# A change to a kernel

A Trainium2 kernel in raw Bass. Each change is traced through the code before it is run; then its result is given, and at the end why.

## The inputs

From the reference program:

~~~python
D_MODEL = 1024
BATCH = 1
SEQ = 256
DEPTH = 1
GRID_W = 64
CTX_LEN = 256
MLA_HEADS = 8
MLA_Q_RANK = 256
MLA_KV_RANK = 256
MLA_NOPE = 64
MLA_ROPE = 32
MLA_V = 64
MLA_SCALE = (MLA_NOPE + MLA_ROPE) ** -0.5
Q_BLOCK = 128
RET_HEADS = 4
RET_DK = 128
RET_DV = 128
RET_CHUNK = 128
D_FF = 2816
CONV_WIDTH = 3
ROPE_BASE = 10000.0
EPS = 1e-6
MLA_WIDTH = MLA_HEADS * MLA_V
RET_WIDTH = RET_HEADS * RET_DV
MIX_WIDTH = MLA_WIDTH + RET_WIDTH
IN_SIZES = (MLA_Q_RANK, MLA_KV_RANK, MLA_ROPE, RET_HEADS * RET_DK, RET_HEADS * RET_DK, RET_WIDTH, RET_WIDTH)
IN_SPLITS = tuple(int(v) for v in np.cumsum(IN_SIZES)[:-1])
IN_COLS = int(sum(IN_SIZES))
CHUNK = 64
D_MIX = D_MODEL
SWA_HEAD_DIM = 64
SWA_HEADS = (D_MIX // 2) // SWA_HEAD_DIM
SWA_KV_HEADS = 2
SWA_WIDTH = SWA_HEADS * SWA_HEAD_DIM
SWA_KV_WIDTH = SWA_KV_HEADS * SWA_HEAD_DIM
WINDOW = 128
WINDOW_CHUNKS = WINDOW // CHUNK
HGRN_HEAD_DIM = 128
HGRN_WIDTH = D_MIX - SWA_WIDTH
D_IN = sum(IN_SIZES_2)
MEM_LEN = 256
def setup_inputs(seed=0):
    out = dict(first_inputs(seed))
    for name, value in second_inputs(seed + 1).items():
        if name != "x":
            out[name + "_2"] = value
    return out
def setup_inputs(seed=0):
    import zlib
    import numpy as np
    out = dict(_drawn_inputs(seed))
    spreads = {}
    factors = {'g_norm1': 7.161,
     'g_q': 8.0,
     'g_kv': 8.0,
     'g_ret': 8.0,
     'g_norm2': 6.408,
     'conv_b': 6.005,
     'sinks_2': 64.0,
     'hgrn_lb_2': 5.966}
    for name, (base, spread) in spreads.items():
        noise = np.random.default_rng([zlib.crc32(name.encode()), seed]).standard_normal(out[name].shape)
        drawn = base * np.exp(spread * noise) if base else spread * noise
        out[name] = __import__('jax').numpy.asarray(drawn.astype(out[name].dtype))
    for name, factor in factors.items():
        out[name] = (out[name] * factor).astype(out[name].dtype)
    return out
~~~

## The kernel

This version passes the check below. Parts that the changes do not touch are left out, as marked.

~~~python
import math
from contextlib import ExitStack
import concourse.bass as bass
import numpy as np
from concourse import mybir
F32 = mybir.dt.float32
F32R = mybir.dt.float32r
U32 = mybir.dt.uint32
ALU = mybir.AluOpType
ACT = mybir.ActivationFunctionType
AX_X = mybir.AxisListType.X
P = 128
# ... lines 13 to 33 left out
UNIT = 1024
NRAW = 6
NSPLIT = 3
# ... lines 37 to 39 left out
C_RCOS = C_ONES + 128
# ... lines 41 to 53 left out
def constants():
# ... lines 55 to 69 left out
    full = np.concatenate([r, r, q, q], axis=1)
    c[:, C_MCOS:C_MSIN] = np.cos(full).reshape(T, P, ROPE).transpose(1, 0, 2).reshape(P, -1)
    c[:, C_MSIN:C_WEXP] = np.sin(full).reshape(T, P, ROPE).transpose(1, 0, 2).reshape(P, -1)
# ... lines 73 to 86 left out
        at = C_SWA + t * P
# ... lines 88 to 92 left out
VEC = {}
# ... lines 94 to 104 left out
        _at += _n
SUMMED = (4, 5, 6, 7, 8, 9, 10, 11)
# ... lines 107 to 117 stand in the diff
    out = []
    def add(name, kind, matrix, c0, cols, kt=KD, nk=2):
        out.append((name, kind, kt, nk, cols, [(0, cols, matrix, c0)]))
    def ada(ps):
        for p in ps:
            add(f"ada{p}", "sum" if p in SUMMED else "direct", a["w_ada"], 512 * p, 512)
    ada((0, 2, 1, 3))
    add("cq", "rows", a["w_in"], 0, 256, nk=4)
    add("rq", "rows", a["w_in"], 544, 512)
    add("ckvpe", "rows", a["w_in"], 256, 256 + ROPE)
    add("rk", "rows", a["w_in"], 544 + 512, 512)
    add("rv", "rows", a["w_in"], 544 + 1024, 512)
    add("rg", "rows", a["w_in"], 544 + 1536, 512)
# ... lines 131 to 134 left out
    ada(SUMMED)
    for p in range(2):
        add(f"wout{p}", "rows", a["w_out"], 512 * p, 512)
    add("wk0", "cols", a["wk_x_2"], 0, 512)
    for p in range(NFF):
        w = a["w_up"]
        out.append((f"up{p}", "cols", KD, 2, 512, [(0, 256, w, 256 * p), (256, 256, w, FF + 256 * p)]))
# ... lines 142 to 144 left out
    add("wk1", "cols", a["wk_x_2"], 512, 512)
    add("fh", "cols", w, 1280, 512)
    add("qa", "cols", w, 0, 512)
    add("qh", "cols", w, 768, 512)
    add("kva", "kva", w, 512, 256, nk=4)
# ... lines 150 to 155 left out
    for p in range(2):
        add(f"wq{p}", "cols", a["wq_x_2"], 512 * p, 512)
# ... lines 158 to 165 left out
NORMS = [("x1", D, 1), ("ctx", D, 1), ("cq", 256, 1), ("ckv", 256, 1), ("ckvc", 256, 1), ("mem", D, 1),
         ("x2", D, 2), ("final", D, 4), ("mixpost", D, 2), ("xpre", D, 1), ("xpost", D, 2), ("ffnpre", D, 1),
         ("ffnpost", D, 2)]
WIDTH = {name: w for name, w, _ in NORMS}
PARTS = {name: n for name, _, n in NORMS}
SUMS_BEFORE, _sums = {}, 0
for _name, _, _n in NORMS:
    SUMS_BEFORE[_name] = _sums
    _sums += T * _n
POWS = ["x1", "ctx", "cq", "ckv", "ckvc", "mem", "ret", "x2", "final", "hgrn",
        "mixpost0", "mixpost1", "xpre", "xpost0", "xpost1", "ffnpre", "ffnpost0", "ffnpost1"]
POW = {name: n for n, name in enumerate(POWS)}
SLOT_NAMES = [name for name in POWS if name[-1] != "1" or name == "x1"]
SLOT = {name: n for n, name in enumerate(SLOT_NAMES)}
POW_COLS = {**{f"{name}{t}": 1 for name in ("mixpost", "xpost", "ffnpost") for t in range(T)}, "ret": 8, "hgrn": 8, "final": 4}
ROUNDS = ([("mla", t, h) for t in range(T) for h in range(MLA_H)]
# ... lines 182 to 186 left out
UNSCALED = ("xpre", "ffnpre")
SHIFTED = ("x1", "ctx", "x2")
SHARED = ("x1", "ctx")
GAIN_OF = {"mem": "g_mem_2", "cq": "g_q", "ckv": "g_kv", "ckvc": "g_kv", "mix": "g_mix_pre_2",
           "xpre": "g_x_pre_2", "ffnpre": "g_ffn_pre_2"}
MLA_PANELS = (6, 7, 8, 9)
FILLERS = {"mla": tuple(f"ada{p}" for p in MLA_PANELS), "swa": ("ih", "gh", "wv0"), "x": ()}
# ... lines 194 to 201 left out
def copied_by_dve(kind, n):
    return kind != "mla" and n % 2 == 1
# ... lines 204 to 210 stand in the diff
    per = 2 if kind == "x" else 8
    return (kind, t, h // per), h % per, h % per == per - 1
def build(nc, a, const, out):
    panels = plan_panels(a)
    units, units_of, summed, direct = [], {name: [] for name, *_ in panels}, [], []
    def add_unit(name, k0, nk, cols, sources, kind):
        units_of[name].append(len(units))
        units.append((name, k0, nk, cols, sources))
        summed.append(kind == "sum")
        direct.append(kind == "direct")
    sums = [(name, k0, nk, cols, sources, kind) for p in SUMMED for name, kind, kt, nk, cols, sources in panels
            if name == f"ada{p}" for k0 in range(0, kt, nk)]
    for name, kind, kt, nk, cols, sources in panels:
        if kind == "sum":
            continue
        for n, k0 in enumerate(LATE_FIRST.get(name, range(0, kt, nk))):
            for other, m in EARLIER.get((name, n), ()):
                _, kind_, _, nk_, cols_, sources_ = next(x for x in panels if x[0] == other)
                add_unit(other, m * nk_, nk_, cols_, sources_, kind_)
            if any((name, n) in early for early in EARLIER.values()):
                continue
            add_unit(name, k0, nk, cols, sources, kind)
            for _ in range(SUMS_BESIDE.get((name, n), 0)):
                add_unit(*sums.pop(0))
    assert not sums
    last_unit = {name: us[-1] for name, us in units_of.items()}
    first_unit = {name: us[0] for name, us in units_of.items()}
    split_units = [u for u in range(len(units)) if not summed[u] and not direct[u]]
    split_of = {u: n for n, u in enumerate(split_units)}
    ends = set(last_unit.values())
# ... lines 241 to 250 stand in the diff
    with ExitStack() as ctx:
        base = (nc.sbuf_base + 63) // 64 * 64
        at = [base]
        top = [0]
        def sb(name, shape, dt=F32):
            nbytes = (int(np.prod(shape[1:])) * 4 + 31) // 32 * 32
            t = nc.alloc_sbuf_tensor_at(name, shape, dt, offset=at[0])
            at[0] += nbytes
            top[0] = max(top[0], at[0])
            return t
        w_hi = [sb(f"w_hi{i}", [P, UNIT], F32R) for i in range(NSPLIT)]
        w_lo = [sb(f"w_lo{i}", [P, UNIT], F32R) for i in range(NSPLIT)]
# ... lines 263 to 268 stand in the diff
        c_parts_at = at[0]
        c_cols = sb("c_cols", [P, KD, 32])
        at[0] = c_parts_at
# ... lines 272 to 285 left out
        hcT_lo = sb("hcT_lo", [P, KD, TOK], F32R)
# ... lines 287 to 292 stand in the diff
        xi_f = sb("xi_f", [P, RH, TOK])
        assert at[0] <= after_hc
        at[0] = after_hc
        rk_row = sb("rk_row", [P, T, 512])
        rq_row = sb("rq_row", [P, T, 512])
        rkf = sb("rkf", [P, T, 512])
        rkb = sb("rkb", [P, T, 512])
        rvc_row = sb("rvc_row", [P, T, 512])
        after_rows = at[0]
        at[0] = after_hc
# ... lines 303 to 306 left out
        at[0] = after_rows
# ... lines 308 to 312 left out
        at[0] = decay_at
        kT1 = sb("kT1", [P, MLA_H // 2, 2 * TOK])
        assert at[0] <= after_ret
        at[0] = after_ret
# ... lines 317 to 320 left out
        at[0] = h_at
# ... lines 322 to 324 left out
        at[0] = h_at
        kT0 = sb("kT0", [P, MLA_H // 2, 2 * TOK])
        kT = (kT0, kT1)
        at[0] = epoch + 4 * (C_END - C_E1 + 3 * D)
# ... lines 329 to 335 left out
        at[0] = epoch
# ... lines 337 to 359 left out
        at[0] = qs_at
        sxqT = sb("sxqT", [P, KD, TOK])
        at[0] = qs_at
        mix_row = sb("mix_row", [P, T, D])
        at[0] = end
# ... lines 365 to 367 left out
        at[0] = top[0]
# ... lines 369 to 374 stand in the diff
        cqT_hi = sb("cqT_hi", [P, 2, TOK], F32R)
        cqT_lo = sb("cqT_lo", [P, 2, TOK], F32R)
        at[0] = fbuf_at
        fbuf = sb("fbuf", [P, 2, 2, TOK])
        k0 = sb("k0", [P, C_RCOS])
        ident = k0[:, C_ID:C_ID + P]
        sel_col = k0[:, C_SEL:C_SEL + 4]
        ones = k0[:, C_ONES:C_ONES + P]
        vcol = [sb(f"vcol{g}", [P, sum(n for _, n in vs)]) for g, vs in enumerate(VEC_GROUPS)]
# ... lines 384 to 404 left out
        at[0] = prob_at
        rstate = sb("rstate", [P, 2, 512])
# ... lines 407 to 417 stand in the diff
        filled = [sem(f"filled{i}") for i in range(8)]
# ... lines 419 to 423 left out
        in_conv = sem("in_conv")
# ... lines 425 to 429 left out
        in_ctxx = sem("in_ctxx")
# ... lines 431 to 495 left out
        def multiplied(eng, i):
            group, _, last = group_of(ROUNDS[i])
# ... lines 498 to 511 left out
        def unit_view(t, u):
            _, _, nk, cols, _ = units[u]
            return t[:, 0:nk * cols]
# ... lines 515 to 587 left out
        def _(pe):
# ... lines 589 to 608 left out
            def halves_of_unit(u, nk):
                slot = split_of[u] % NSPLIT
                return (unit_view(w_hi[slot], u).rearrange("p (k n) -> p k n", k=nk),
                        unit_view(w_lo[slot], u).rearrange("p (k n) -> p k n", k=nk))
            def keep_busy(o, n):
                for _ in range(n):
                    pe.transpose(o, ident, ident)
            def panel(name, outs, step, before=None):
                _, kind, kt, nk, cols, _ = next(x for x in panels if x[0] == name)
# ... lines 618 to 697 left out
            def turn(name, wait_src=None, pairs=None, banks=None):
                src = turn_src(name)
                kt = next(x[1] for x in TURNS if x[0] == name)
                if name in UNSCALED:
                    pass
                elif wait_src is None:
                    rows_scaled(pe, name)
                else:
                    wait_src()
                if name in UNSCALED:
                    ps_ = list(pairs or range(kt // 2))
                    for p in ps_:
                        claim(("turn", name, p), banks[p % len(banks)] if banks else next_small())
                    for t in range(T):
                        if t:
                            keep_busy(ps(("turn", name, ps_[0]))[:, P:2 * P], BUSY.get(name, 0))
                        for p in ps_:
                            pe.wait_ge(res_ready, RES[BEFORE[name]] - 2 * T + 2 * t + p // 2 + 1)
                            o = ps(("turn", name, p))
                            for kk in range(2):
                                c = (kk * T + t) * P
                                ins = pe.transpose(o[:, c:c + P], src(t, 2 * p + kk), ident)
                            if t == T - 1:
                                fill(ins, ("turn", name, p))
                    return
                for p in pairs or range(kt // 2):
                    use = ("turn", name, p)
                    o = claim(use, banks[p % len(banks)] if banks else next_small())
                    for kk in range(2):
                        for t in range(T):
                            c = (kk * T + t) * P
                            ins = pe.transpose(o[:, c:c + P], src(t, 2 * p + kk), ident)
                    fill(ins, use)
            def turn_before(name):
                done = set()
                def before(k):
                    if k // 2 not in done:
                        done.add(k // 2)
# ... lines 736 to 738 left out
            def turn_vectors(g, b=None):
                n = vcol[g].shape[1]
                o = claim(("vec", g), next_small() if b is None else b)
# ... lines 742 to 745 left out
                else:
                    pe.wait_ge(in_conv, 16 * 4)
                fill(pe.transpose(o[:, 0:n], vrow[g][0:n, :], ident[0:n, 0:n]), ("vec", g))
# ... lines 749 to 756 stand in the diff
                        ins = pe.matmul(ps(use)[j:j + 32, 0:TOK], c_cols[:, k0 + kk, :],
                                        w[:, kk, half * TOK:(half + 1) * TOK],
                                        start=u == first_unit[name], stop=u == last_unit[name])
                if u == last_unit[name]:
                    fill(ins, use)
                else:
                    ins.then_inc(direct_used, 1)
            def sum_spread(p, b=None):
                use = ("spread", p)
                o = claim(use, next_small() if b is None else b)
                m = sum_of(p)
                pe.wait_ge(unit_ready, by_dve[last_unit[f"ada{p}"]])
# ... lines 769 to 774 left out
            def ada_spread(p, b):
                use = ("spread", p)
                o = claim(use, b)
                emptied(pe, (f"ada{p}", 0))
                for off in range(2):
                    ins = pe.matmul(o[:, 4 * off:4 * off + 4], ada_row(p)[:, off * P:(off + 1) * P], sel_col,
                                    start=True, stop=True)
                fill(ins, use)
            turn_vectors(0, 4)
            for p, b in ((0, 0), (2, 1), (1, 6), (3, 7)):
                claim((f"ada{p}", 0), b)
            idle = ps(("ada3", 0))[:, 0:P]
            keep_busy(idle, BUSY["start"])
            pe.wait_ge(csilu_ready, 3)
            for u in units_of["ada0"]:
                direct_unit(u)
                keep_busy(idle, BUSY["ada"])
            turn_vectors(1, 2)
            pe.wait_ge(in_sel, 16)
            ada_spread(0, 3)
# ... lines 795 to 822 stand in the diff
            turn("x1", None, range(3, 4), (6,))
            next(rq)
            next(rg)
            run(cq)
            run(rg)
# ... lines 828 to 834 stand in the diff
            run(ckvpe)
            rk = rows_steps("rk", hT_hi, hT_lo, None, cT, b=0)
            for _ in range(3):
                next(rk)
            turn("mem")
            run(rk)
            rv = rows_steps("rv", hT_hi, hT_lo, None, cT, b=4)
            for _ in range(3):
                next(rv)
            turn("cq", None, None, (0,))
            run(rv)
            rows_panel("uq0", cqT_hi, cqT_lo, turn_before("cq"))
            turn("ckv", None, None, (2,))
            turn("ckvc", None, None, (3,))
            for what, src in (("rk", rk_row), ("rq", rq_row)):
                for t in range(T):
                    use = ("rT", what, t)
                    o = claim(use, next_small())
                    pe.wait_ge(ret_row_ready, 2 * (what == "rk") + t + 1)
# ... lines 854 to 856 left out
            for d, kd in enumerate((rkf, rkb)):
                use = ("rstate", d)
                o = claim(use, next_small())
                for t in range(T):
                    emptied(pe, ("rk", T + t))
                    emptied(pe, ("rv", T + t))
# ... lines 863 to 867 left out
            for what in ("rk", "rq"):
# ... lines 869 to 877 left out
            rows_panel("uq1", cqT_hi, cqT_lo)
# ... lines 879 to 930 left out
            def attend(kind, work=()):
                rounds = [r for r in ROUNDS if r[0] == kind]
                start = ROUND[rounds[0]]
                def score(r):
                    i = ROUND[r]
                    _, t, h = r
# ... lines 937 to 969 left out
                def times_values(r):
                    i = ROUND[r]
                    _, t, h = r
                    group, at_, last = group_of(r)
# ... lines 974 to 978 left out
                    nk = key_tiles(kind, t)
# ... lines 980 to 1011 left out
            def mixed(kind, sem_):
                for t in range(T):
                    emptied(pe, ("o", kind, t, 0))
                if sem_ is not None:
# ... lines 1016 to 1184 left out
            for _ in range(LEAD["swa"]):
# ... lines 1186 to 1230 left out
            gated_rows("ffnpre")
        @block.sync
# ... lines 1233 to 1241 stand in the diff
                        ready(sp, (units[v][0], 0))
                    else:
                        sp.wait_ge(direct_used, inner_direct[v])
                dst = unit_view(raw[slot], u).rearrange("p (k n) -> p k n", k=nk)
# ... lines 1246 to 1252 stand in the diff
                            sp.dma_start(vrow[g][r:r + n, :], vec_src[name]).then_inc(done, 16)
                for t in range(T):
                    if u == (1, 3)[t]:
                        sp.dma_start(res[:, t, :], a["x"][t * P:(t + 1) * P, :]).then_inc(in_x[t], 16)
                if u == units_of["rg"][2]:
                    sp.dma_start(in_ctx[:, :, :], a["ctx"].rearrange("(t p) d -> p t d", p=P)).then_inc(in_ctxx, 16)
                if u == last_unit["qa"]:
# ... lines 1260 to 1266 stand in the diff
                    sp.wait_ge(gate_zero, 1)
                    sp.dma_start(gate[0:1, 0, :], a["b_ada"][2 * D:3 * D].partition_broadcast(1)).then_inc(in_gate, 16)
# ... lines 1269 to 1275 left out
        def _(pool):
# ... lines 1277 to 1280 left out
            for n, name in enumerate(POWS):
                r, c = (SLOT[name], 0) if name in SLOT else (SLOT[name[:-1] + "0"], 1)
                w = c + POW_COLS.get(name, T)
# ... lines 1284 to 1286 left out
        def _(act):
# ... lines 1288 to 1293 left out
            fed = [0]
            def feed(name, held=0):
                feed_units(reach(last_unit[name] + 1 if name else 0, held))
            def feed_units(stop):
                while fed[0] < min(stop, len(units)):
                    u = fed[0]
                    fed[0] += 1
# ... lines 1301 to 1310 stand in the diff
                while summed[n] or direct[n]:
                    n += 1
                feed_units(n + 1 if stop is None else min(n + 1, stop))
            for name, _ in VEC_GROUPS[0]:
                g, r, n = VEC[name]
                act.dma_start(vrow[g][r:r + n, :], vec_src[name]).then_inc(in_c, 16)
            act.dma_start(k0[:, C_SEL:C_RCOS], const[:, C_SEL:C_RCOS]).then_inc(in_sel, 16)
# ... lines 1318 to 1329 left out
            def turn(name, after=None, pairs=None):
                kt = next(x[1] for x in TURNS if x[0] == name)
                hi, _, c = turn_dst(name)
                limit = reach(last_unit[after] + 1, 1) if after else 0
                if name in GAIN_OF:
                    emptied(act, ("vec", VEC[GAIN_OF[name]][0]))
                for p in pairs or range(kt // 2):
                    if p != 1:
                        feed_one(limit)
                    use = ("turn", name, p)
                    dst = hi[:, 2 * p:2 * p + 2, c:c + TOK]
                    if name in SHIFTED:
                        emptied(act, use)
                        act.activation(dst, fbuf[:, p % 2, :, :], ACT.Copy).then_inc(turn_hi, 1)
                        continue
                    ready(act, use)
                    if name in GAIN_OF:
                        act.activation(hi[:, 2 * p, c:c + TOK], ps(use)[:, 0:TOK], ACT.Copy,
                                       scale=vec(GAIN_OF[name], 2 * p))
                        act.activation(hi[:, 2 * p + 1, c:c + TOK], ps(use)[:, TOK:2 * TOK], ACT.Copy,
                                       scale=vec(GAIN_OF[name], 2 * p + 1)).then_inc(turn_hi, 1)
                    else:
                        act.activation(dst, ps(use)[:, :].rearrange("p (k t) -> p k t", k=2),
                                       ACT.Copy).then_inc(turn_hi, 1)
            def full(name, p):
                use = ("turn", name, p)
                ready(act, use)
                act.wait_ge(acol_ready, ACOLS[name, p // 2])
                before = turn_lo_at[name, p] - 2
                if before > 0:
                    act.wait_ge(turn_lo, before)
                for kk in range(2):
                    gain, shift = gain_shift(name, 2 * p + kk)
                    ins = act.activation(fbuf[:, p % 2, kk, :], ps(use)[:, kk * TOK:(kk + 1) * TOK], ACT.Identity,
                                         scale=gain, bias=shift)
                free(ins, use)
# ... lines 1366 to 1371 left out
            for i, name in enumerate(("c", "c_ctx")):
                _, c, n = VEC[name]
                act.activation(c_cols[:, :, i], ps(use)[:, c:c + n], ACT.Silu).then_inc(csilu_ready, 1)
            _, c, n = VEC["c"]
# ... lines 1376 to 1383 left out
            for name, _ in VEC_GROUPS[1]:
                g, r, n = VEC[name]
                act.dma_start(vrow[g][r:r + n, :], vec_src[name]).then_inc(in_vec, 16)
            def ada(p):
                use = (f"ada{p}", 0)
                ready(act, use)
                free(act.activation(ada_row(p), ps(use)[:, 0:TOK], ACT.Copy), use)
            for t in range(T):
                act.wait_ge(in_x[t], 16)
                square("x1", 0, t, res[:, t, :])
                if t == 0:
# ... lines 1395 to 1409 stand in the diff
            full("x1", 3)
            turn("x1", None, range(3, 4))
            feed_units(last_unit["cq"] + 1)
# ... lines 1413 to 1415 left out
            feed_units(last_unit["rg"] + 1)
            scale_row("ctx", in_ctx[:, 1, :], in_ctx[:, 1, :])
            feed_units(last_unit["rq"] + 1)
            for t in range(T):
# ... lines 1420 to 1432 stand in the diff
            act.dma_start(row[:, :, :], a["mem_2"].rearrange("(t p) d -> p t d", p=P)).then_inc(in_mem, 16)
            feed("rq")
            for t in range(T):
                emptied(act, ("cq", t))
                square("cq", 0, t, cq_row[:, t, :])
            feed("ckvpe")
            for t in range(2 * T):
                use = ("ckvpe", t)
# ... lines 1441 to 1443 left out
            for t in range(2 * T):
                emptied(act, ("ckvpe", t))
# ... lines 1446 to 1449 left out
            feed_units(last_unit["rk"] + 1)
# ... lines 1451 to 1464 left out
            feed("rk", 1)
            for h in range(RH):
# ... lines 1467 to 1474 stand in the diff
                dst = rv_row if t < T else rvc_row
# ... lines 1476 to 1478 left out
            for t in range(T):
                use = ("rT", "rq", t)
# ... lines 1481 to 1484 left out
            for p in range(2):
                feed_units(min(reach(last_unit[f"uq{p}"] + 1), last_unit["ukv1"] + 1))
# ... lines 1487 to 1491 left out
            def copy_gate(p):
                use = ("spread", p)
# ... lines 1494 to 1497 left out
            for p in range(2):
                feed_units(last_unit["ukv1"] + 1)
# ... lines 1500 to 1521 left out
            def attend(kind, events={}):
# ... lines 1523 to 1525 left out
                base_unit = first_unit[FILLERS[kind][0]] if kind == "swa" else None
                def exponentials(r):
                    i = ROUND[r]
                    _, t, h = r
                    n = key_tiles(kind, t) * P
                    src = fbuf[:, i % 2, 0, 0:n] if kind == "swa" else ps(("score",) + r)[:, 0:n]
# ... lines 1532 to 1704 left out
            feed_units(last_unit["wv1"] + 1)
            turn("xpre", "wv1")
            feed("wv1")
            square_res("xpre", "mixpost")
            copy_row("wv1", Vx[:, :, 512:])
            for p in range(2):
                feed(f"wq{p}", p)
# ... lines 1712 to 1722 left out
            turn("ffnpre")
            feed_units(first_unit["gu0"] + NSPLIT)
            square_res("ffnpre", "xpost")
# ... lines 1726 to 1730 left out
            act.wait_ge(rstd_ready, POW["ffnpre"] + 1)
            for p in range(NFF):
                feed_units(last_unit[f"gu{p}"] + 1)
                if p:
                    round_product(p - 1)
                feed(f"gu{p}", 1)
                for t in range(T):
# ... lines 1738 to 1740 left out
                    act.activation(sg[:, p % 2, t, :], ps((f"gu{p}", t))[:, 0:TOK], ACT.Silu,
                                   scale=rstd[:, SLOT["ffnpre"], t:t + 1]).then_inc(sg_ready, 1)
                feed(f"gu{p}")
# ... lines 1744 to 1750 left out
        def _(dve):
# ... lines 1752 to 1757 left out
            fed = [0]
            def feed(name, held=0):
                feed_units(reach(last_unit[name] + 1 if name else 0, held))
            def accumulate(u, ks=None):
# ... lines 1762 to 1770 stand in the diff
                    elif chunk in GATES:
                        for p in SUM_AFTER.get(chunk, ()):
                            ready(dve, ("spread", p))
                        dve.wait_ge(in_gate, 32)
                        ins = dve.scalar_tensor_tensor(acc, w, csilu[:, 0, 0:1], gate_of(chunk), ALU.mult, ALU.add)
                    else:
                        for p in SUM_AFTER.get(chunk, ()):
                            ready(dve, ("spread", p))
                        ins = dve.tensor_scalar(acc, w, csilu[:, 0, 0:1], None, ALU.mult)
                    if k < k0 + nk - 1:
# ... lines 1781 to 1783 left out
            def feed_units(stop):
                while fed[0] < min(stop, len(units)):
                    u = fed[0]
                    fed[0] += 1
                    if direct[u]:
                        continue
                    if summed[u]:
                        if units[u][1]:
                            dve.wait_ge(unit_ready, by_dve[u] - 1)
                        k0, nk = units[u][1:3]
                        accumulate(u, range(k0 + 1, k0 + nk) if units[u - 1][0].startswith("down") else None)
                        continue
                    if units[u][0].startswith("down") and u + 1 < len(units) and summed[u + 1]:
                        if units[u + 1][1]:
                            dve.wait_ge(unit_ready, by_dve[u] - 1)
# ... lines 1799 to 1805 stand in the diff
                n = SLOT[name]
# ... lines 1807 to 1828 left out
            def turn(name, after=None, pairs=None, events={}):
                kt = next(x[1] for x in TURNS if x[0] == name)
                hi, lo, c = turn_dst(name)
                scaled = name in SHIFTED
                limit = reach(last_unit[after] + 1, 1) if after else 0
                def full(p):
                    use = ("turn", name, p)
                    ready(dve, use)
                    before = turn_lo_at[name, p] - 2 if p >= 2 else turn_lo_at[name, 0] - 1
                    if before:
                        dve.wait_ge(turn_lo, before)
                    if name in SHARED:
                        dve.wait_ge(acol_ready, ACOLS[name, p // 2])
                    for kk in range(2):
                        gain, shift = gain_shift(name, 2 * p + kk)
                        src = ps(use)[:, kk * TOK:(kk + 1) * TOK]
                        ins = dve.tensor_scalar(fbuf[:, p % 2, kk, :], src, gain, shift, ALU.mult, ALU.add)
                    free(ins, use)
                def rest(p):
                    use = ("turn", name, p)
                    h, l = hi[:, 2 * p:2 * p + 2, c:c + TOK], lo[:, 2 * p:2 * p + 2, c:c + TOK]
                    dve.wait_ge(turn_hi, turn_hi_at[name, p])
                    if scaled:
                        dve.tensor_tensor(l, fbuf[:, p % 2, :, :], h.bitcast(F32), ALU.subtract).then_inc(turn_lo, 1)
                    elif name in GAIN_OF:
                        for kk in range(2):
                            ins = dve.scalar_tensor_tensor(l[:, kk, :], ps(use)[:, kk * TOK:(kk + 1) * TOK],
                                                           vec(GAIN_OF[name], 2 * p + kk), h[:, kk, :].bitcast(F32),
                                                           ALU.mult, ALU.subtract)
                        free(ins, use)
                    else:
                        free(dve.tensor_tensor(l, ps(use)[:, :].rearrange("p (k t) -> p k t", k=2), h.bitcast(F32),
                                               ALU.subtract), use)
                chosen = list(pairs or range(kt // 2))
                feed_units(min(fed[0] + 1, limit))
                if scaled:
                    full(chosen[0])
                for p in chosen:
                    if scaled and p + 1 in chosen and not full_by_act(name, p + 1):
                        full(p + 1)
                    if p in events:
                        events[p]()
                    rest(p)
                    if p in (1, 2):
                        feed_units(min(fed[0] + 1, limit))
# ... lines 1874 to 1877 left out
            def spread(p):
                use = ("spread", p)
# ... lines 1880 to 1898 left out
            variance("x1")
            columns(1)
            scale_rows("x1", [res[:, 0, :]], [row[:, 0, :]])
            emptied(dve, ("vec", 1))
# ... lines 1903 to 1910 stand in the diff
            gain_column(0, modc[:, 8:16], "g_norm1", [("spread", 1), ("spread", 3)], slice(KD // 2, KD))
            turn("x1", None, range(2, 4), {3: lambda: feed_units(units_of["rg"][2] + 1)})
            gain_column(2, modx[:, 8:16], "g_norm1", [])
            feed_units(last_unit["cq"] + 1)
            variance("ctx")
# ... lines 1916 to 1923 stand in the diff
                return dve.tensor_tensor(dst1, a1, b0, ALU.add)
# ... lines 1925 to 1946 left out
            feed("rq")
            dve.wait_ge(in_k1, 16)
            for t in range(T):
                rope_ret(("rq", t), t, rq_row)
# ... lines 1951 to 1958 left out
            feed("ckvpe")
            for name in ("cq", "ckv", "ckvc"):
                variance(name)
# ... lines 1962 to 1967 stand in the diff
            step(dve.tensor_tensor(lbc[:, 3, :], lbc[:, 1, :], lbc[:, 2, :], ALU.add))
# ... lines 1969 to 1998 left out
            for t in range(T):
# ... lines 2000 to 2011 stand in the diff
                ready(dve, use)
                for d, dst in enumerate((rkf, rkb)):
                    for h in range(RH):
# ... lines 2015 to 2023 stand in the diff
                free(dve.tensor_copy(rkT[:, :, t * P:(t + 1) * P], ps(use)[:, :].rearrange("p (h t) -> p h t", h=RH)), use)
# ... lines 2025 to 2036 left out
            feed_units(min(reach(last_unit["uq0"] + 1), last_unit["ukv1"] + 1))
            dve.wait_ge(xi_ready, 2 * RH)
            for t in range(T):
                emptied(dve, ("rT", "rq", t))
            for d in range(2):
                dve.tensor_tensor(xi[d][:, :, :], xi[d][:, :, :], rqT[:, :, :], ALU.mult).then_inc(qx_ready, 1)
            feed_units(last_unit["ukv1"] + 1)
# ... lines 2044 to 2049 left out
            for t in range(T):
                emptied(dve, ("rg", t))
                step(dve.tensor_tensor(sgate[:, t, :], sgate[:, t, :], g_ret[:, :], ALU.mult))
            def more_sums(n):
                feed_units(fed[0] + n)
            for t in range(2 * T):
                emptied(dve, ("ckvpe", t))
# ... lines 2057 to 2102 left out
            def attend(kind, events={}):
# ... lines 2104 to 2106 left out
                def maxima(r):
                    i = ROUND[r]
                    _, t, h = r
# ... lines 2110 to 2155 left out
            def divide(r):
                kind, t, _ = r
                group, n, _ = group_of(r)
# ... lines 2159 to 2411 left out
            dve.wait_ge(rstd_ready, POW["ffnpre"] + 1)
# ... lines 2413 to 2426 left out
                    free(dve.scalar_tensor_tensor(prod_row(p, t), ps(use)[:, TOK:], rstd[:, SLOT["ffnpre"], t:t + 1],
                                                  sg[:, p % 2, t, :], ALU.mult, ALU.mult), use)
# ... lines 2429 to 2449 left out
~~~

## The check

Each version is built for the chip and then run in the instruction-level simulator with its race detector on. The run must end, and the outputs must be finite and agree with the reference within bounds. A version can fail by a data race, a semaphore race, a deadlock, NaN or inf, wrong values, a read of memory that it has not written, or a refusal by the build. The simulator fills memory that was never written with NaN and refuses most reads of bytes that still belong to an earlier tile.

## Change 1, to the kernel above

~~~diff
--- before.py
+++ after.py
@@ -107,11 +107,10 @@
 GATES = (4, 5, 10, 11)
 SUM_AFTER = {8: (4, 5), 10: (6, 7)}
 SUMS_BESIDE = {**{(name, n): 1 for name in ("rk", "rv") for n in range(4) if name == "rv" or n % 2},
-               ("rv", 3): 2, ("uq0", 0): 1, ("ukv1", 0): 14,
+               ("uq0", 0): 1, ("uq1", 0): 1, ("ukv1", 0): 14,
                ("wout1", 0): 1, ("wout1", 1): 1,
                **{(f"down{p}", n): 1 for p, n in ((0, 0), (0, 2), (0, 4), (0, 6), (0, 8), (0, 10), (1, 4), (1, 6))}}
-EARLIER = {("ada1", 0): (("cq", 0),), ("ada1", 1): (("rq", 0),), ("ada1", 2): (("rq", 1),),
-           ("ada3", 2): (("rg", 0),), ("cq", 1): (("rg", 1), ("rq", 2), ("rg", 2)), ("rq", 3): (("rg", 3),),
+EARLIER = {("ada1", 0): (("rq", 0), ("cq", 0)), ("ada3", 0): (("rq", 1), ("rg", 0)), ("cq", 1): (("rg", 1), ("rq", 2), ("rg", 2)), ("rq", 3): (("rg", 3),),
            ("wout2_0", 0): (("wv1", 0), ("wv1", 1)),
            ("wo0", 0): (("wo0", 0), ("wo0", 1), ("wo1", 0))}
 def plan_panels(a):
@@ -204,7 +203,7 @@
 SWA_DENSE = (0, 1, 2, 3, 4, 5, 6, 9, 11, 13, 15)
 def swa_units(n):
     return LEAD["swa"] + sum(r < n for r in SWA_DENSE)
-BUSY = {"score": 8, "start": 24, "spread": 8, "ada": 4, "ffnpre": 14, "gu0": 8}
+BUSY = {"score": 8, "start": 18, "spread": 22, "ada": 2, "ffnpre": 14, "gu0": 8}
 BY_ROW_TILE = ("wout2_1", "wo1", "dn1")
 def group_of(r):
     kind, t, h = r
@@ -241,10 +240,17 @@
     inner = np.cumsum([u not in ends and not summed[u] and not direct[u] for u in range(len(units))]).tolist()
     by_dve = np.cumsum([not d for d in direct]).tolist()
     inner_direct = np.cumsum([u not in ends and direct[u] for u in range(len(units))]).tolist()
-    landed, _count = {}, [0] * NRAW
+    early = units_of["ada1"] + units_of["ada3"]
+    landed, slot_of, held_by, _count, _owner, _ring = {}, {}, {}, [0] * (NRAW + len(early)), {}, 0
     for u, (_, _, _, _, sources) in enumerate(units):
-        _count[u % NRAW] += 16 * len(sources)
-        landed[u] = _count[u % NRAW]
+        if u in early:
+            slot = NRAW + early.index(u)
+        else:
+            slot = _ring % NRAW
+            _ring += 1
+        _count[slot] += 16 * len(sources)
+        landed[u], slot_of[u], held_by[u] = _count[slot], slot, _owner.get(slot)
+        _owner[slot] = u
     def reach(u, held=0):
         n = sum(x < u for x in split_units) + NSPLIT - 1 - held
         return split_units[min(n, len(split_units) - 1)] + 1
@@ -263,6 +269,9 @@
         h_at = at[0]
         hT_hi = sb("hT_hi", [P, KD, TOK], F32R)
         hT_lo = sb("hT_lo", [P, KD, TOK], F32R)
+        memT_at = at[0]
+        early_raw = [sb(f"raw{NRAW + i}", [P, UNIT]) for i in range(2)]
+        at[0] = memT_at
         memT_hi = sb("memT_hi", [P, KD, TOK], F32R)
         epoch = at[0]
         gate = sb("gate", [P, 2, D])
@@ -287,6 +296,7 @@
         after_hc = at[0]
         vrow = [sb(f"vrow{g}", [P, P]) for g in range(len(VEC_GROUPS))]
         in_ctx = sb("in_ctx", [P, T, D])
+        early_raw += [sb(f"raw{NRAW + i}", [P, UNIT]) for i in range(2, 6)]
         at[0] = shared
         ckvT_hi = sb("ckvT_hi", [P, 2, 2 * TOK], F32R)
         ckvT_lo = sb("ckvT_lo", [P, 2, 2 * TOK], F32R)
@@ -369,6 +379,9 @@
         raw = [sb(f"raw{i}", [P, UNIT]) for i in range(NRAW)]
         res = sb("res", [P, T, D])
         row = sb("row", [P, T, D])
+        memT_at = at[0]
+        early_raw += [sb(f"raw{NRAW + i}", [P, UNIT]) for i in range(6, len(early))]
+        at[0] = memT_at
         memT_lo = sb("memT_lo", [P, KD, TOK], F32R)
         junk = sb("junk", [P, D])
         fbuf_at = at[0]
@@ -407,11 +420,12 @@
         rtmp = sb("rtmp", [P, 2, 512])
         assert at[0] == after_prob
         akz = (akT, fbuf[:, :, 1, :])
+        raw += early_raw
         assert top[0] <= nc.sbuf_usable_end, (top[0], nc.sbuf_usable_end)
         bank = [ctx.enter_context(nc.psum_tensor(f"bank{i}", [P, 512], F32)) for i in range(8)]
         def sem(name):
             return ctx.enter_context(nc.semaphore(name))
-        raw_landed = [sem(f"raw_landed{i}") for i in range(NRAW)]
+        raw_landed = [sem(f"raw_landed{i}") for i in range(NRAW + len(early))]
         w_hi_ready = sem("w_hi_ready")
         unit_ready = sem("unit_ready")
         w_used = sem("w_used")
@@ -749,8 +763,8 @@
             def direct_unit(u):
                 name, k0, nk, cols, _ = units[u]
                 use = (name, 0)
-                pe.wait_ge(raw_landed[u % NRAW], landed[u])
-                w = unit_view(raw[u % NRAW], u).rearrange("p (k n) -> p k n", k=nk)
+                pe.wait_ge(raw_landed[slot_of[u]], landed[u])
+                w = unit_view(raw[slot_of[u]], u).rearrange("p (k n) -> p k n", k=nk)
                 for kk in range(nk):
                     for half in range(2):
                         j = 32 * (2 * kk + half)
@@ -795,28 +809,25 @@
             for u in units_of["ada2"][:3]:
                 direct_unit(u)
                 keep_busy(idle, BUSY["ada"])
+            direct_unit(last_unit["ada2"])
             turn("x1", None, range(1), (4,))
-            direct_unit(last_unit["ada2"])
+            ada_spread(2, 2)
             turn("x1", None, range(1, 2), (5,))
-            ada_spread(2, 2)
-            keep_busy(idle, BUSY["spread"])
-            direct_unit(units_of["ada1"][0])
             keep_busy(idle, BUSY["spread"])
             cT = (hcT_hi, hcT_lo)
             x1_before = turn_before("x1")
             cq = rows_steps("cq", hT_hi, hT_lo, x1_before, b=0)
             rq = rows_steps("rq", hT_hi, hT_lo, x1_before, b=2)
             rg = rows_steps("rg", hT_hi, hT_lo, x1_before, b=4)
+            next(rq)
             next(cq)
-            direct_unit(units_of["ada1"][1])
-            next(rq)
-            for u in units_of["ada1"][2:]:
+            for u in units_of["ada1"]:
                 direct_unit(u)
             next(rq)
             ada_spread(1, 6)
+            next(rg)
             for u in units_of["ada3"]:
                 direct_unit(u)
-            next(rg)
             ada_spread(3, 6)
             turn("x1", None, range(2, 3), (7,))
             next(rg)
@@ -828,7 +839,7 @@
             turn("ctx", None, None, (6, 7, 0, 1))
             run(rq)
             ckvpe = rows_steps("ckvpe", hT_hi, hT_lo, turn_before("ctx"), cT, b=4)
-            for _ in range(2):
+            for _ in range(3):
                 next(ckvpe)
             for g in range(2, len(VEC_GROUPS)):
                 turn_vectors(g, g - 2)
@@ -1233,9 +1244,9 @@
         def _(sp):
             sp.dma_start(ident, const[:, C_ID:C_ID + P]).then_inc(in_ident, 16)
             for u, (name, k0, nk, cols, sources) in enumerate(units):
-                slot = u % NRAW
-                if u >= NRAW:
-                    v = u - NRAW
+                slot = slot_of[u]
+                if held_by[u] is not None:
+                    v = held_by[u]
                     if not direct[v]:
                         sp.wait_ge(unit_ready, by_dve[v])
                     elif v in ends:
@@ -1246,7 +1257,7 @@
                 for c0, width, matrix, m0 in sources:
                     src = matrix[k0 * P:(k0 + nk) * P, m0:m0 + width].rearrange("(k p) n -> p k n", p=P)
                     sp.dma_start(dst[:, :, c0:c0 + width], src).then_inc(raw_landed[slot], 16)
-                for group, done, at_unit in ((2, in_conv, last_unit["rq"]), (3, in_conv, last_unit["rq"])):
+                for group, done, at_unit in ((2, in_conv, last_unit["ckvpe"]), (3, in_conv, last_unit["ckvpe"])):
                     if u == at_unit:
                         for name, _ in VEC_GROUPS[group]:
                             g, r, n = VEC[name]
@@ -1260,7 +1271,7 @@
                     sp.wait_ge(res_ready, RES["down"])
                     for n, g in enumerate(("g_mix_post_2", "g_x_post_2", "g_ffn_post_2")):
                         sp.dma_start(g_post[:, n, :], a[g].partition_broadcast(P)).then_inc(in_post, 16)
-                if u == last_unit["ada3"] + 4:
+                if u == units_of["ckvpe"][1]:
                     sp.dma_start(lgam[:, :], a["ret_decay"].partition_broadcast(P)).then_inc(in_decay, 16)
                     sp.dma_start(k1[:, :], const[:, C_RCOS:C_E1]).then_inc(in_k1, 16)
                     sp.dma_start(g_ret[:, :], a["g_ret"].partition_broadcast(P)).then_inc(in_gains, 16)
@@ -1301,10 +1312,10 @@
                     if summed[u] or direct[u]:
                         continue
                     n = split_of[u]
-                    act.wait_ge(raw_landed[u % NRAW], landed[u])
+                    act.wait_ge(raw_landed[slot_of[u]], landed[u])
                     if n >= NSPLIT:
                         released(act, split_units[n - NSPLIT])
-                    act.activation(unit_view(w_hi[n % NSPLIT], u), unit_view(raw[u % NRAW], u),
+                    act.activation(unit_view(w_hi[n % NSPLIT], u), unit_view(raw[slot_of[u]], u),
                                    ACT.Copy).then_inc(w_hi_ready, 1)
             def feed_one(stop=None):
                 n = fed[0]
@@ -1395,15 +1406,16 @@
                     ada(0)
             scale_row("x1", res[:, 1, :], row[:, 1, :])
             ada(2)
+            feed_units(first_unit["rq"] + 1)
+            turn("x1", None, range(1))
+            full("x1", 1)
             feed_units(first_unit["cq"] + 1)
-            full("x1", 1)
-            turn("x1", None, range(2))
-            feed_units(first_unit["rq"] + 1)
+            turn("x1", None, range(1, 2))
             feed_units(units_of["rq"][1] + 1)
+            feed_units(first_unit["rg"] + 1)
             ada(1)
-            feed_units(first_unit["rg"] + 1)
+            feed_units(units_of["rg"][1] + 1)
             ada(3)
-            feed_units(units_of["rg"][1] + 1)
             feed_units(units_of["rq"][2] + 1)
             turn("x1", None, range(2, 3))
             feed_units(units_of["rg"][2] + 1)
@@ -1420,13 +1432,13 @@
                 use = ("cq", t)
                 ready(act, use)
                 free(act.activation(cq_row[:, t, :], ps(use)[:, 0:256], ACT.Copy), use)
+            feed_units(units_of["ckvpe"][1] + 1)
             full("ctx", 1)
             turn("ctx", None, range(2))
             for t in range(T):
                 use = ("rg", t)
                 ready(act, use)
                 free(act.activation(sgate[:, t, :], ps(use)[:, :], ACT.Silu), use)
-            feed_units(first_unit["ckvpe"] + 1)
             full("ctx", 3)
             turn("ctx", None, range(2, 4))
             ready(act, ("turn", "x1", 3))
@@ -1467,8 +1479,9 @@
                 act.wait_ge(decay_ready, h + 1)
                 act.activation(decay[:, h, :, :], decay[:, h, :, :], ACT.Exp).then_inc(decay_exp_ready, 1)
             xi_tables(1)
+            feed_units(last_unit["uq0"] + 1)
+            turn("cq")
             feed("rv", 1)
-            turn("cq")
             for t in range(2 * T):
                 use = ("rv", t)
                 ready(act, use)
@@ -1762,9 +1775,9 @@
                 name, k0, nk, cols, _ = units[u]
                 chunk = int(name[3:])
                 acc = sum_of(chunk)
-                dve.wait_ge(raw_landed[u % NRAW], landed[u])
+                dve.wait_ge(raw_landed[slot_of[u]], landed[u])
                 for k in ks or range(k0, k0 + nk):
-                    w = raw[u % NRAW][:, (k - k0) * cols:(k - k0 + 1) * cols]
+                    w = raw[slot_of[u]][:, (k - k0) * cols:(k - k0 + 1) * cols]
                     if k:
                         settle()
                         ins = dve.scalar_tensor_tensor(acc, w, csilu[:, 0, k:k + 1], acc, ALU.mult, ALU.add)
@@ -1799,7 +1812,7 @@
                         accumulate(u + 1, range(units[u + 1][1], units[u + 1][1] + 1))
                     n = split_of[u]
                     dve.wait_ge(w_hi_ready, n + 1)
-                    dve.tensor_tensor(unit_view(w_lo[n % NSPLIT], u), unit_view(raw[u % NRAW], u),
+                    dve.tensor_tensor(unit_view(w_lo[n % NSPLIT], u), unit_view(raw[slot_of[u]], u),
                                       unit_view(w_hi[n % NSPLIT], u).bitcast(F32), ALU.subtract).then_inc(unit_ready, 1)
             def variance(name):
                 c, w, parts = SUMS_BEFORE[name], WIDTH[name], PARTS[name]
@@ -1903,8 +1916,9 @@
             spread(0)
             spread(2)
             gain_column(0, modc[:, 8:16], "g_norm1", [("spread", 0), ("spread", 2)], slice(0, KD // 2))
-            turn("x1", None, range(2), {0: lambda: feed_units(first_unit["cq"] + 1)})
-            feed_units(units_of["rq"][1] + 1)
+            turn("x1", None, range(2), {0: lambda: feed_units(first_unit["rq"] + 1),
+                                         1: lambda: feed_units(first_unit["cq"] + 1)})
+            feed_units(first_unit["rg"] + 1)
             spread(1)
             feed_units(units_of["rg"][1] + 1)
             spread(3)
@@ -1916,8 +1930,8 @@
             feed_units(last_unit["rg"] + 1)
             scale_rows("ctx", [in_ctx[:, 0, :]], [in_ctx[:, 0, :]])
             feed_units(last_unit["rq"] + 1)
+            feed_units(units_of["ckvpe"][1] + 1)
             turn("ctx", None, range(2))
-            feed_units(first_unit["ckvpe"] + 1)
             turn("ctx", None, range(2, 4))
             def turn_pairs(dst0, dst1, a0, a1, b0, b1):
                 step(dve.tensor_tensor(dst0, a0, b1, ALU.subtract))
@@ -1962,6 +1976,7 @@
             scale_rows("cq", [cq_row[:, t, :] for t in range(T)], [cq_row[:, t, :] for t in range(T)])
             scale_rows("ckv", [ckv_row[:, t, :] for t in range(T)], [ckv_row[:, t, :] for t in range(T)])
             scale_rows("ckvc", [ckv_row[:, T + t, :] for t in range(T)], [ckv_row[:, T + t, :] for t in range(T)])
+            feed_units(last_unit["rk"] + 1)
             variance("mem")
             scale_rows("mem", [row[:, 0, :]], [row[:, 0, :]])
             dve.wait_ge(lb_exp_ready, 1)
@@ -2000,12 +2015,11 @@
                 emptied(dve, ("ckvpe", t))
                 step(rope_mla(kpe_row[:, t:t + 1, :], t, 1))
                 settle()
-            feed_units(last_unit["rk"] + 1)
             turn("mem")
             feed("rk", 1)
             for t in range(T):
                 rope_ret(("rk", t), t, rk_row)
-            feed_units(fed[0] + 1)
+            feed_units(units_of["rv"][2] + 1)
             dve.wait_ge(wctx_ready, 8)
             for t in range(T):
                 use = ("rk", T + t)
@@ -2015,9 +2029,10 @@
                         ins = dve.tensor_scalar(dst[:, t, h * P:(h + 1) * P], ps(use)[:, h * P:(h + 1) * P],
                                                 wctx[:, d, h, t:t + 1], RET_SCALE, ALU.mult, ALU.mult)
                 free(ins, use)
-                feed_units(fed[0] + 1)
-            feed("rv", 1)
+                feed_units(units_of["rv"][3] + 1)
+            feed_units(last_unit["uq0"] + 1)
             turn("cq")
+            feed_units(last_unit["uq1"] + 2)
             for t in range(T):
                 use = ("rT", "rk", t)
                 ready(dve, use)
~~~

### Trace

**Step 1. The diff, hunk by hunk.**
- `SUMS_BESIDE`, `EARLIER`: moves one sum from beside rv 3 to beside uq1, and reorders the early units.
- `BUSY`: counts of dummy transposes.
- `early`, `slot_of`, `held_by`: eight dedicated raw slots (6 to 13) for ada1 and ada3; the other units share a six-slot ring.
- SBUF: raw6,7 over `memT_hi`; raw8..11 after `in_ctx`; raw12,13 over `memT_lo`. `raw_landed` grows to 14 semaphores.
- PE: `direct_unit` slots; order of ada2, x1 turns, rq, cq, ada1, rg, ada3; a third `next(ckvpe)`.
- SP: slot waits; vrow groups 2,3 move to the last ckvpe unit; lgam/k1/g_ret/gate move to ckvpe[1].
- ACT and DVE: slot lookup; feed order around x1, ctx, rk, rv, uq0, uq1.

**Step 2. Unit order and sum count.** KD is 8, so ada and rq panels have 4 units and cq has 2. Units: ada0 0-3, ada2 4-7, rq0 8, cq0 9, ada1 10-13, rq1 14, rg0 15, ada3 16-19, rg1 20, rq2 21, rg2 22, cq1 23, rg3 24, rq3 25, ckvpe 26-29. Each `EARLIER` unit is skipped later by the `any(...)` test. Sums: 2 (rk) + 4 (rv) + 1 + 1 + 14 + 2 + 8 = 32 = 8 panels x 4, so `assert not sums` holds.

**Step 3. Does PE consume the split units in that order?** Cumulative counts such as `inner` need this. PE: `next(rq)` 8, `next(cq)` 9, ada1, `next(rq)` 14, `next(rg)` 15, ada3, `next(rg)` 20, `next(rq)` 21, `next(rg)` 22, `run(cq)` 23, `run(rg)` 24, `run(rq)` 25. The sequence is monotone, and `direct_used` also rises in unit order. Counts agree.

**Step 4. Ring slots.** Ring positions: ada0 in 0-3, ada2 in 4,5,0,1, rq0 2, cq0 3, rq1 4, rg0 5, rg1 0, rq2 1, rg2 2, cq1 3, rg3 4, rq3 5, ckvpe0 0, ckvpe1 1. `held_by`: cq0 waits `ready(sp, ("ada0", 0))`; rg1 waits for ada2_2 through `direct_used`; rq2 waits for the fill of ada2; rg2 waits unit_ready 1; ckvpe1 waits for rq2, by_dve 6. Early slots have one owner each in this kernel, so no wait is due. `landed` accumulates per slot, and every reader uses `slot_of`.

**Step 5. Bytes of the early slots.** A raw slot is 4096 bytes per partition. `memT_hi` is 8 x 256 x 4 = 8192, exactly two slots, so `gate` at `epoch` is untouched. `memT_lo` likewise holds two, so `junk` is untouched. vrow (4 x 512) plus `in_ctx` (8192) put raw8..11 at after_hc + 10240 to 26624. They lie over part of `rkf`, `rkb`, `rvc_row` and 6144 bytes past `after_rows`; the tensors there are left out.

**Step 6. Can a later writer reach those bytes while PE still reads ada3?** rkf/rkb are written by DVE after `spread(3)`, which follows PE's `ada_spread(3, 6)`. mem turns follow too. The constants DMA may land there: at ckvpe[1] SP has waited `unit_ready` 6, the DVE subtraction of rq2. DVE feeds rq2 only in event 3 of `turn("x1", None, range(2, 4), ...)`, after `spread(3)`. Leaving it at the old `last_unit["ada3"] + 4` (unit 23, wait 2) would not have given this order. ACT writes such as `cq_row` and `sgate` follow `ada(3)`, which needs the ada3 fill.

**Step 7. Start of x1, for deadlock.** ACT: `ada(2)`, rq0 (hi 1), copy of turn 0, `full("x1", 1)`, cq0 (hi 2), copy of turn 1, rq1, rg0. DVE: `full(0)`, event 0 feeds rq0 on hi 1, `rest(0)`, event 1 feeds cq0 on hi 2, `rest(1)`, rq1, rg0. PE: turn 0 in bank 4, spread 2 in bank 2, turn 1 in bank 5, rq0, cq0. ACT's rg0 (n=3) waits for rq0, which needs only turn lo 0 and unit_ready 1. No circle.

**Step 8. Bank reuse in the middle.** rg claims banks 4,5: turn 0 is freed by DVE `full(0)`, turn 1 by ACT `full("x1", 1)`. ACT does rg0, `ada(1)`, rg1 (needs cq0 consumed), `ada(3)`. PE does ada1, rq1, spread 1, rg0, ada3, spread 3. DVE `spread(1)` empties bank 6 before spread 3. Does any dummy transpose hit bank 7 after ada3 starts? The last `keep_busy(idle, ...)` shown precedes `next(rq)`, before ada3.

**Step 9. ctx.** ACT feeds ckvpe1 (n=11) before `full("ctx", 1)`; it needs rg3 (n=8), and `run(rg)` precedes the ctx turns on PE. cq's banks 0,1 are copied out by ACT before that. The third `next(ckvpe)` needs unit 28 (n=12). `feed("rq")` is reach(26): 10 + 2 = 12, so both engines feed it; n=12 needs rq3, consumed by `run(rq)` earlier. DVE then waits `in_k1`, whose DMA is issued at unit 27. `in_conv` is issued at unit 29 behind unit_ready 8 (cq1), with the same count of 64.

**Step 10. The early rk feed on DVE.** rk3 is n=17 and needs hi 18; ACT feeds it after squaring ckv and needs rk0 consumed. rk0 needs banks 0,1 free of vec 2,3. Does DVE free those only after the new feed? The lines that free them are left out. If ACT frees them, it must do so before its own rk3 feed, or the old version would also stop. If DVE does, the left-out block before `feed("ckvpe")` could hold it; this stays unconfirmed.

**Step 11. rv and uq.** Taking the left-out panel order as uq0, uq1: rk 30,31,33,34; rv 36,38,40,42; uq0 44, sum 45, uq1 46, sum 47. `feed("rk", 1)` reaches n=19 (rv1). ACT `feed_units(last_unit["uq0"] + 1)` does n=20,21,22, needing rk3, rv0, rv1, all consumable. Raw slot for 44 is held by unit 38, already processed by DVE. DVE feeds rv2 before the third `next(rv)`, then rv3, uq0, `turn("cq")`. ACT's `feed("rv", 1)` reaches n=23 (uq1) after its cq copy and needs rv2, which PE consumed before the cq turn. DVE then feeds uq1 and the sum at last+1. The first gate sum, unit 32, waits `in_gate` 32, issued at 27.

**Step 12. Weighing.** No printed line gives a fault. The riskiest access is the unguarded early DMA into raw8..11; overwriting is closed by DVE's `spread(3)` and ACT's `ada(3)`. The remaining risks are an unseen tensor past `after_rows` that is live early, and the unseen release of vec 2,3. The forecast is a pass.

Verdict before the run: it passes the check (chance of passing: 78 in 100).

### Result

The version passed the check. It also gave the right result on a Trainium2 chip.

## Why change 1 passed

A near version failed with a data race:

~~~text
RaceCondition: Single-core race (core 0)
WRITE(in_ctx_78) without proper synchronization with prior op WRITE(raw10_84) that updates raw_landed10 to 16, but this WRITE only waited on raw_landed10 >= 0. Both are SDMA packets (numbered per (queue, engine) ring, over the whole run, in the order their producers registered them): prior is packets on HWDGE queue of SP (qSPDynamicHW) engines 0,1,2,3,4,5,6,7,8,9,10,11,12,13,14,15 (#19 on engine 0); current is packets on HWDGE queue of SP (qSPDynamicHW) engines 0,1,2,3,4,5,6,7,8,9,10,11,12,13,14,15 (#26 on engine 0): same ring (engine 0), but no packet from #19 up to (not including) #26 carrie [cut]
[cut]
~~~

From that version to this one:

~~~diff
--- before.py
+++ after.py
@@ -297,4 +297,5 @@
         vrow = [sb(f"vrow{g}", [P, P]) for g in range(len(VEC_GROUPS))]
         in_ctx = sb("in_ctx", [P, T, D])
+        early_raw += [sb(f"raw{NRAW + i}", [P, UNIT]) for i in range(2, 6)]
         at[0] = shared
         ckvT_hi = sb("ckvT_hi", [P, 2, 2 * TOK], F32R)
@@ -305,7 +306,4 @@
         rk_row = sb("rk_row", [P, T, 512])
         rq_row = sb("rq_row", [P, T, 512])
-        rkf_at = at[0]
-        early_raw += [sb(f"raw{NRAW + i}", [P, UNIT]) for i in range(4, len(early))]
-        at[0] = rkf_at
         rkf = sb("rkf", [P, T, 512])
         rkb = sb("rkb", [P, T, 512])
@@ -383,5 +381,5 @@
         row = sb("row", [P, T, D])
         memT_at = at[0]
-        early_raw += [sb(f"raw{NRAW + i}", [P, UNIT]) for i in range(2, 4)]
+        early_raw += [sb(f"raw{NRAW + i}", [P, UNIT]) for i in range(6, len(early))]
         at[0] = memT_at
         memT_lo = sb("memT_lo", [P, KD, TOK], F32R)
@@ -423,5 +421,5 @@
         assert at[0] == after_prob
         akz = (akT, fbuf[:, :, 1, :])
-        raw += early_raw[4:6] + early_raw[:4] + early_raw[6:]
+        raw += early_raw
         assert top[0] <= nc.sbuf_usable_end, (top[0], nc.sbuf_usable_end)
         bank = [ctx.enter_context(nc.psum_tensor(f"bank{i}", [P, 512], F32)) for i in range(8)]
@@ -831,5 +829,4 @@
             for u in units_of["ada3"]:
                 direct_unit(u)
-            next(rg)
             ada_spread(3, 6)
             turn("x1", None, range(2, 3), (7,))
~~~

Where it could most easily break is a DMA landing in an early slot that another DMA also writes. SP issues `in_ctx` at `units_of["rg"][2]` (unit 22), after ada3 (units 16 to 19), with no wait on any `raw_landed`. Allocating `early_raw` for `range(2, 6)` right after `in_ctx` keeps it right. With four vrow groups, `in_ctx` spans `after_hc` + 2048 to 10240 and raw8 starts at 10240.

The near version put raw10 to raw13 at `rkf_at`, which is `after_hc` + 8192. raw10 therefore shared 2048 bytes with `in_ctx`. Its reordered `raw +=` still gave slot 10 to raw10, the first ada3 unit, which matches the message's `raw_landed10` and `WRITE(in_ctx_78)` against `WRITE(raw10_84)`. The message says the later write waited only on `raw_landed10 >= 0`. The deciding rule is in the message and in the Trainium skill's DMA page: two DMA writes of the same bytes on one queue or engine are not ordered by it, and a wait on the first one's completion orders them. No printed wait there covers PE's read of that slot either; that pair is likely unsafe too, but is not named.

The constants' DMA, moved to `units_of["ckvpe"][1]`, waits for `unit_ready` 6, which DVE reaches after `spread(3)`.

The trace in hindsight. The forecast was right. Step 5 decided it: raw8..11 at `after_hc` + 10240 to 26624 lie clear of `in_ctx`. Step 6 adds the wait for the later constants. The trace never named the `in_ctx` DMA at unit 22 as the threatening writer, although its address sum excludes it. The pass settles for the simulator the two doubts of step 12: a tensor past `after_rows` live early, and the release of vec 2,3 in step 10. Both rested on left-out lines, and step 11 took the panel order uq0, uq1 as given; the correct result on the chip is separate evidence.

To carry over. When staging buffers are laid over memory used later, list each DMA into those bytes by offset and issue point, and require either disjoint bytes or a completion wait, since a shared queue does not order two DMA writes to the same bytes.
